# A change to a kernel

A Trainium2 kernel in raw Bass. Each change is traced through the code before it is run; then its result is given, and at the end why.

## The inputs

From the reference program:

~~~python
D_MODEL = 1024
BATCH = 1
SEQ = 256
DEPTH = 2
GRID_W = 64
CTX_LEN = 256
N_MIXERS = 2
N_POOL_GROUPS = 4
POOL_WINDOWS = (2, 4, 8, 16)
POOL_GROUP_DIM = D_MODEL // N_POOL_GROUPS
HEAD_DIM = 128
N_Q_HEADS = D_MODEL // HEAD_DIM
N_KV_HEADS = 2
Q_PER_KV = N_Q_HEADS // N_KV_HEADS
QKV_DIM = (N_Q_HEADS + 2 * N_KV_HEADS) * HEAD_DIM
ROPE_THETA = 10000.0
Q_BLOCK = 128
D_FF = 4 * D_MODEL
N_MOD = 6
EPS = 1e-6
N_POOL_LAYERS = (DEPTH + 1) // 2
N_ATTN_LAYERS = DEPTH // 2
DEPTH_2 = 4
N_MIXERS_2 = 3
HEAD_DIM_2 = 64
PLE_DIM = 256
D_FF_2 = 4 * D_MODEL
NORM_EPS = 1e-6
NEG_INF = -1e30
REL_BUCKETS = 32
REL_MAX_DIST = 128
REL_HEADS = D_MODEL // HEAD_DIM_2
DA_HEADS = D_MODEL // (2 * HEAD_DIM_2)
DA_IN = 3 * D_MODEL
NSA_HEADS = D_MODEL // HEAD_DIM_2
NSA_KV_GROUPS = 4
NSA_GROUP_SIZE = NSA_HEADS // NSA_KV_GROUPS
NSA_CMP_LEN = 32
NSA_CMP_STRIDE = 16
NSA_CMP_HIDDEN = 256
NSA_SEL_LEN = 64
NSA_TOP_N = 16
NSA_WINDOW = 512
NSA_Q_CHUNK = 64
NSA_FORCE_SCORE = 1e4
def setup_inputs(seed=0):
    out = dict(first_inputs(seed))
    for name, value in second_inputs(seed + 1).items():
        if name != "x":
            out[name + "_2"] = value
    return out
def setup_inputs(seed=0):
    import zlib
    import numpy as np
    out = dict(_drawn_inputs(seed))
    spreads = {}
    factors = {'g_q': 8.0, 'g_k': 8.0, 'da_subln_2': 3.255}
    for name, (base, spread) in spreads.items():
        noise = np.random.default_rng([zlib.crc32(name.encode()), seed]).standard_normal(out[name].shape)
        drawn = base * np.exp(spread * noise) if base else spread * noise
        out[name] = __import__('jax').numpy.asarray(drawn.astype(out[name].dtype))
    for name, factor in factors.items():
        out[name] = (out[name] * factor).astype(out[name].dtype)
    return out
~~~

## The kernel

This version passes the check below. Parts that the changes do not touch are left out, as marked.

~~~python
import math
from contextlib import ExitStack
import numpy as np
import concourse.bass as bass
from concourse import mybir
from concourse.alu_op_type import AluOpType as ALU
F32 = mybir.dt.float32
F32R = mybir.dt.float32r
ACT = mybir.ActivationFunctionType
AX = mybir.AxisListType
P = 128
D = 1024
KT = D // P
SEQ = 256
TT = SEQ // P
GRID_W = 64
# ... lines 17 to 19 left out
BUCKETS = 32
NEG8 = -8e30
CMP_LEN, CMP_STRIDE = 32, 16
N_CMP = (SEQ - CMP_LEN) // CMP_STRIDE + 1
NC = 16
# ... lines 25 to 30 stand in the diff
AHEAD = 2
def shape_constants():
    t = np.arange(SEQ)
    pool = np.zeros((len(WINDOWS), SEQ, SEQ), np.float32)
# ... lines 35 to 39 left out
    half = P // 2
    freq = np.power(np.float32(10000.0), -np.arange(0, half, 2, dtype=np.float32) / half)
    row, col = (t // GRID_W).astype(np.float32), (t % GRID_W).astype(np.float32)
# ... lines 43 to 67 left out
STEPS = {
# ... lines 69 to 75 left out
    "scalar_forgetting": ("forget_cols", "forget_steps"),
    "vector_preparation": ("cond_steps", "cond_split", "cond_padded", "sel_rows", "wp_lo", "diff_full0", "diff_full1", "bias_rows", "mod_parts", "mod_sum", "mod_cols", "pre_scale", "gate_gain", "cols_full", "diag_r", "diag", "diff_lo", "ple_lo", "ple_mixed"),
    "vector_layer1": ("rope_scaled", "rotate_swap", "rotate_cos", "rotated", "k1_rotated", "k1_ctx", "q1_rotated", "score1_top", "recip1"),
    "vector_sparse": ("blk_full", "blk_lo", "wg_hi", "wg_split", "gelu", "half_r", "gate_half", "spread_hid", "v_block", "cmp_bias", "cmp_biased", "cmp_max",
# ... lines 80 to 86 stand in the diff
class Ticks:
    def __init__(self, make):
        self.make, self.semaphores, self.count, self.value = make, {}, {}, {}
    def begin(self):
        self.count = {}
    def mark(self, signal, *key, by=1):
        name = SHARED.get(signal, signal)
        if name not in self.semaphores:
            self.semaphores[name] = self.make(name)
        self.count[name] = self.count.get(name, 0) + by
        self.value[(signal,) + key] = (self.semaphores[name], self.count[name])
        return self.semaphores[name], by
    def also(self, event, same):
        self.value[event] = self.value[same]
    def at(self, signal, *key):
        return self.value.get((signal,) + key, (None, 0))
# ... lines 103 to 110 left out
        self.engine, self.passed = engine, {}
    def wait_ge(self, semaphore, value):
        if self.passed.get(semaphore.name, 0) < value:
            self.passed[semaphore.name] = value
            self.engine.wait_ge(semaphore, value)
def view(base, offset, dims):
    return bass.AP(base.tensor, base.offset + offset, [list(base.ap[0])] + [list(d) for d in dims])
# ... lines 118 to 129 left out
def half(a, ch):
    return a[:, ch * 512:ch * 512 + 512]
def _build(nc, A, out, ctx):
    sb = lambda name, shape, dt=F32: ctx.enter_context(nc.sbuf_tensor(name, shape, dt))
    ticks = Ticks(lambda name: ctx.enter_context(nc.semaphore(name)))
    mark, at = ticks.mark, ticks.at
    twins = {}
    def with_twin(name, shape):
        with nc.sbuf_tensor(name, shape, F32) as full:
            pass
        parts = sb(name + "_split", shape, F32R)
# ... lines 141 to 144 left out
    raw = [with_twin(f"raw{i}", [P, CHUNK])[0] for i in range(RAW_SLOTS)]
    hi = [sb(f"hi{i}", [P, CHUNK], F32R) for i in range(HI_SLOTS)]
    x_rows = sb("x_rows", [P, TT, D])
    ctx_rows, _ = with_twin("ctx_rows", [P, TT, D])
# ... lines 149 to 155 stand in the diff
    diag = sb("diag", [P, 4, P])
    mod_select = sb("mod_select", [5, 2])
    sel_rows = sb("sel_rows", [5, 2, P])
    gqk = sb("gqk", [P, 2, P])
    r_row = sb("r_row", [P, SEQ])
    mask_src = sb("mask_src", [P, SEQ])
    wf_hi = sb("wf_hi", [P, 128], F32R)
    wg_hi = sb("wg_hi", [P, 384], F32R)
    head_row = sb("head_row", [P, 8])
    valid = sb("valid", [P, TT])
    cmp_bias = sb("cmp_bias", [P, 512])
# ... lines 167 to 171 left out
    bank = lambda i: psum[:, i, :]
    table_dram = nc.dram_tensor("bias_tiles", [16, P, SEQ], F32)
    cursor = [0]
    def scalars(n):
# ... lines 176 to 182 stand in the diff
    def plan_half_k(w, c0, c1):
        for c in range(c0, c1, 512):
            for k in range(2):
                plan.append(w[k * 512:(k + 1) * 512, c:c + 512].rearrange("(k p) n -> p k n", p=P))
    def plan_rows(w):
        for k in range(0, w.shape[0], 256):
            plan.append(w[k:k + 256, :].rearrange("(k p) n -> p k n", p=P))
    def plan_modulation(w, m):
        plan_half_k(w, m * D, m * D + D)
    def plan_mlp0(w1, w2, w_ada):
        halves = [(layer, m * D + ch * 512) for layer, m in MLP0_MODS for ch in range(2)]
        for q in range(QUARTERS):
            for n in range(4):
# ... lines 196 to 202 stand in the diff
                    plan.append(w2[r:r + 512, ch * 512:ch * 512 + 512].rearrange("(k p) n -> p k n", p=P))
    def plan_mlp(w1, w2):
        for q in range(QUARTERS + 1):
            if q < QUARTERS:
                plan_stationary(w1, q * D, q * D + D)
            if q > 0:
                plan_rows(w2[(q - 1) * D:q * D, :])
    MLP0_MODS = [(0, 5)] + [(1, m) for m in MOD_ORDER]
# ... lines 211 to 218 left out
    for i in range(4):
# ... lines 220 to 237 left out
        else:
            plan_half_k(A["fox_w_in_2"][0], 2 * D, 3 * D)
            plan_stationary(A["fox_w_in_2"][0], 0, 2 * D)
            plan_rows(A["fox_w_out_2"][0])
        plan.append(A["ple_w_2"][i].rearrange("(k p) n -> p k n", p=P))
        plan_mlp(A["mlp_w1_2"][i], A["mlp_w2_2"][i])
        plan_rows(A["ple_gate_w_2"][i])
    WIDE_FROM, WIDE_TO = 20, 20 + 60
    ahead = lambda n: AHEAD + 1 if WIDE_FROM <= n < WIDE_TO else AHEAD
    def chunk_parts(n):
# ... lines 248 to 253 stand in the diff
    cond_tanh = scalars(2 * KT).rearrange("p (k n) -> p k n", n=2)
    norm_scale = scalars(8)
    rms_scale, rms_parts = scalars(4), scalars(8)
    mod_cols = scalars(2 * 4 * KT * 2).rearrange("p (l m k n) -> p l m k n", l=2, m=4, k=KT)
# ... lines 258 to 387 left out
    def tensor_program(e, w):
        freed = [None] * 8
        chunk = [0]
        def mm(out_, lhs, rhs, start, stop):
            return e.matmul(out_, lhs, rhs, start=start, stop=stop, skip_group_check=True)
        def bank_wait(*banks):
            for b in banks:
                if freed[b]:
                    w.wait_ge(*at(*freed[b]))
# ... lines 397 to 400 left out
        def take():
            got = peek()
            chunk[0] += 1
            return got
        def turn_vectors(part, rows):
# ... lines 406 to 408 left out
            e.transpose(bank(0)[:, 0:rows], vector_rows[0:rows, :], ident[0:rows, 0:rows]).then_inc(*mark("vectors_turned", part))
            freed[0] = ("vector_cols", part)
        def half_modulation(layer, m, ch):
            for k_half in range(2):
                n, parts = take()
                w.wait_ge(*at("cond_split"))
                bank_wait(ch)
                for k in range(4):
                    for p, part in enumerate(parts):
                        last = k == 3 and p == 1
                        step = mm(bank(ch), cond[:, k_half * 4 + k, :], part[:, k, :], k_half == 0 and k == 0 and p == 0, k_half == 1 and last)
                step.then_inc(*mark("chunk_used", n))
            freed[ch] = ("mods_row", layer, m, ch)
        def mod_rows(signal, key, layer, m, slot, which, first_bank):
            for ch in range(2):
                w.wait_ge(*at("sel_rows", which))
# ... lines 425 to 439 stand in the diff
            for b in range(KT // 2):
                bk = first_bank + b
                bank_wait(bk)
                for j in range(2):
                    k = 2 * b + j
                    for t in range(TT):
                        w.wait_ge(*at("diag", key, t))
                        step = mm(bank(bk)[:, (2 * j + t) * P:(2 * j + t + 1) * P], rows[:, t, k * P:(k + 1) * P], diag[:, t, :], True, True)
# ... lines 448 to 459 left out
        def rows_product(cols, n_k, key, ready, first_bank=0, begin=True, end=True, first_k=0, second_tile=None):
# ... lines 461 to 466 left out
            for group in groups:
# ... lines 468 to 489 left out
                else:
                    step.then_inc(*mark("chunk_used", chunks[-1][0]))
# ... lines 492 to 505 left out
        def mlp(key, cols_key):
            for q in range(QUARTERS + 1):
                if q < QUARTERS:
                    for n in range(KT // 2):
# ... lines 510 to 515 left out
                        step.then_inc(*mark("chunk_used", c))
# ... lines 517 to 522 left out
        def pool_tokens(n):
            w.wait_ge(*at("at_pool"))
            for c in range(KT):
# ... lines 526 to 528 left out
                for t in range(TT):
                    w.wait_ge(*at("h_rows", 2 * n + t))
                    rows = h_row(2 * n + t)[:, c * P:(c + 1) * P]
# ... lines 532 to 554 left out
        def layer0_mixer():
# ... lines 556 to 569 left out
            mm(bank(3)[0:16, 0:BIAS_W], rel, onehot, True, True).then_inc(*mark("bias_product"))
# ... lines 571 to 585 left out
        def last_quarter():
            q, taken = QUARTERS - 1, []
            for pair in range(2):
                for ch in range(2):
                    for n in range(2):
# ... lines 591 to 604 left out
                        if pair == 1:
                            if n == 0:
                                step.then_inc(*mark("chunk_used", used))
                            else:
                                ticks.also(("chunk_used", used), ("y0", q, ch, 3))
        def layer0_mlp():
# ... lines 611 to 620 left out
            for q in range(QUARTERS):
                for n in range(KT // 2):
# ... lines 623 to 631 left out
                    ticks.also(("chunk_used", used), ("hid0_product", q, f))
                    if n < MLP0_HALVES[q]:
                        at_half = sum(MLP0_HALVES[:q]) + n
                        if at_half in (2, 3):
# ... lines 636 to 644 stand in the diff
                for ch in range(2):
                    for n in range(2):
                        used, parts = take()
                        for i in range(4):
                            if n == 0:
                                bank_wait(i)
                            for j in range(4):
                                w.wait_ge(*at("hid0", q, 4 * n + j))
                                for m, (lhs, rhs) in enumerate(three([c[:, 4 * n + j, i * P:(i + 1) * P] for c in (f0_h, f0_l)], [c[:, j, :] for c in parts])):
                                    step = mm(bank(i), lhs, rhs, n == 0 and j == 0 and m == 0, n == 1 and j == 3 and m == 2)
# ... lines 655 to 657 left out
                        if n == 0:
                            step.then_inc(*mark("chunk_used", used))
                        else:
                            ticks.also(("chunk_used", used), ("y0", q, ch, 3))
        def project(tiles, banks, chunks, cols_key, signal, *key):
            for i in tiles:
# ... lines 664 to 670 left out
                step.then_inc(*mark(signal, *key, i))
        def layer1_attention():
# ... lines 673 to 711 left out
            def scores(i):
# ... lines 713 to 716 left out
                mm(bank(bk), q1_cols[:, h, t * P:(t + 1) * P], k1_cols[:, h // (HQ // HKV), :], True, True).then_inc(*mark("score1", i))
# ... lines 718 to 726 left out
            def values(i):
# ... lines 728 to 732 left out
                w.wait_ge(*at("v1_rows", AT - 1))
                bank_wait(ok)
                for k in range(AT):
                    step = mm(bank(ok)[:, 0:SEQ], kv_rows[:, k, v * P:(v + 1) * P], p1_cols[:, h % 2, k, :], k == 0, k == AT - 1)
# ... lines 737 to 743 stand in the diff
            c, parts = take()
            bk = 4 + n % 4 if bk is None else bk
            bank_wait(bk)
            for j in range(2):
                step = hidden_tile(bank(bk)[:, j * SEQ:(j + 1) * SEQ], parts, (slim_h, slim_l), lambda b: ("cols", cols_key, b), j)
            step.then_inc(*mark("chunk_used", c))
            if (n == 1 and signal == "qk_cols") or (n == 0 and signal == "nsa_natural"):
# ... lines 751 to 782 left out
        def differential(i, a, cols_key, second_tile):
# ... lines 784 to 786 left out
            def scores(h):
                w.wait_ge(*at("qk_cols", i, 7))
                w.wait_ge(*at("q_zeros", i, 1))
# ... lines 790 to 834 left out
        def forgetting(i, cols_key, second_tile):
# ... lines 836 to 863 left out
            def scores(h):
# ... lines 865 to 867 left out
                w.wait_ge(*at("pad_ones", 3))
# ... lines 869 to 881 left out
            def values(h):
# ... lines 883 to 887 left out
                w.wait_ge(*at("v_zeros", i))
# ... lines 889 to 901 left out
        def make_v(b, first_bank, cols_key, second_tile=None):
# ... lines 903 to 915 left out
        def sparse(i, cols_key, second_tile):
# ... lines 917 to 919 left out
            def shift_tokens(b):
# ... lines 921 to 923 left out
                mm(bank(6 + b), swap, natural[b].rearrange("p m n -> p (m n)"), True, True).then_inc(*mark("swapped", b))
# ... lines 925 to 929 left out
            def swap_k(b):
                w.wait_ge(*at("nsa_k", b))
                bank_wait(6 + b)
                mm(bank(6 + b), swap, nsa_k[:, b, 0, :, :].rearrange("p m n -> p (m n)"), True, True).then_inc(*mark("k_swapped", b))
                freed[6 + b] = ("nsa_k_swapped", b)
            def hidden_product(b):
                for c in range(2):
# ... lines 937 to 943 left out
                    step.then_inc(*mark("chunk_used", used))
# ... lines 945 to 1059 left out
        for t in range(TT):
            w.wait_ge(*at("diag", "mlp1", t))
            for k in range(KT):
                if t == 0 and k % 2 == 0:
                    bank_wait(4 + k // 2)
                step = mm(bank(4 + k // 2)[:, (2 * (k % 2) + t) * P:(2 * (k % 2) + t + 1) * P], x_rows[:, t, k * P:(k + 1) * P], diag[:, t, :], True, True)
                if t == 1 and k % 2:
# ... lines 1067 to 1073 stand in the diff
        for i in range(4):
            turn_tile(f"mix{i}", X_BEFORE[i], 4, 0)
            second_tile = lambda: turn_tile(f"mix{i}", X_BEFORE[i], 4, 1)
            if i % 3 == 0:
# ... lines 1078 to 1104 left out
    def scalar_program(e, w):
        chunk, split = [0], [0]
        act = e.activation
        def split_to(n):
# ... lines 1109 to 1117 stand in the diff
            split_to(n + ahead(n))
            if not later:
                chunk[0] += 1
            return n
        def peek():
            split_to(chunk[0] + ahead(chunk[0]))
        spent = {}
        def spare_square(src, dst, halves, width, *event):
# ... lines 1126 to 1129 left out
            act(square_out[:, 512 * halves[0]:512 * halves[0] + width], src, ACT.Square, accum_out=dst).then_inc(*mark(*event))
        def square(src, dst, junk):
            return act(junk, src, ACT.Square, accum_out=dst)
        def vector_columns(part, lo, rows):
            w.wait_ge(*at("vectors_turned", part))
            act(vector_cols[:, lo:rows], bank(0)[:, lo:rows], ACT.Copy).then_inc(*mark("vector_cols", part))
        def half_modulation(layer, m, slot, ch, take=take):
            for k_half in range(2):
                n = take()
            w.wait_ge(*at("chunk_used", n))
            if (layer, m) in ROW_FREED:
                w.wait_ge(*at(*ROW_FREED[layer, m]))
            act(half(mods[0:4, slot, :], ch), bank(ch)[0:4, :], ACT.Copy).then_inc(*mark("mods_row", layer, m, ch))
# ... lines 1143 to 1146 left out
        def to_cols_squares(key, rows, x_key, i0, full, *ready):
            for r in ready:
                w.wait_ge(*at(*r))
            for t in range(TT):
                for ch in range(2):
                    w.wait_ge(*at("x", x_key, i0 + t, ch))
                square(rows[:, t, :], norm_scale[:, t:t + 1], full[:, :, t * P:(t + 1) * P]).then_inc(*mark("cols_square", key, t))
# ... lines 1154 to 1190 left out
        def mlp(key, before):
            w.wait_ge(*at(*before))
            c0 = chunk[0]
            for q in range(QUARTERS + 1):
                if q < QUARTERS:
                    hh, hl = hidden_parts(q)
                    for n in range(KT // 2):
# ... lines 1198 to 1200 left out
                        w.wait_ge(*at("chunk_used", c))
                        if q >= 2:
                            w.wait_ge(*at("chunk_used", c0 + 11 + 8 * (q - 2)))
# ... lines 1204 to 1210 left out
        def layer0_mixer():
# ... lines 1212 to 1214 left out
            def stats(n):
                rows, arrived = ((x_rows, "at_x"), (ctx_rows, "at_ctx"))[n]
                w.wait_ge(*at(arrived))
                for t in range(TT):
                    i = 2 * n + t
                    square(rows[:, t, :], stats0[:, i:i + 1], hcols[:, i * D:(i + 1) * D]).then_inc(*mark("square0", i))
# ... lines 1221 to 1225 left out
            def pooled_cols(n):
                w.wait_ge(*at("pre_scale", 0, 1, 1))
# ... lines 1228 to 1258 left out
            w.wait_ge(*at("wp_scaled"))
# ... lines 1260 to 1284 left out
            w.wait_ge(*at("diag", "mlp0.0", 1))
# ... lines 1286 to 1288 left out
        def layer0_mlp():
# ... lines 1290 to 1295 left out
            for q in range(QUARTERS):
                for n in range(KT // 2):
                    take()
                    for j in range(2):
# ... lines 1300 to 1303 left out
                        else:
                            w.wait_ge(*at("y0", q - 1, 1, 3))
                        act(twin(f0_l[:, f, :]), bank(4 + f % 4), ACT.Relu).then_inc(*mark("relu0", q, f))
                        w.wait_ge(*at("hid0_square", q, f))
# ... lines 1308 to 1314 stand in the diff
                    continue
                for ch in range(2):
                    for n in range(2):
                        take()
                        if n == 1 and q == 0:
                            for i in range(4):
                                w.wait_ge(*at("y0", q, ch, i))
                                act(half(y0_rows[:, i, :], ch), bank(i), ACT.Copy).then_inc(*mark("y0_first", ch, i))
        def layer1_attention():
# ... lines 1324 to 1329 left out
            def blocks(n):
                w.wait_ge(*at("mod_cols", 1, 0))
                w.wait_ge(*at("pre_scale", 1, 1, 1))
# ... lines 1333 to 1354 left out
            def query_scales(c):
                src, dst, ss = query_heads(c)
                head_scales(src, dst, ss, f"q1{c}", ("q1_normed", c))
            def turn_queries(c):
                w.wait_ge(*at("cols", "attn1.1", 3))
# ... lines 1360 to 1432 left out
        def wide_values(i, signal, dst, src):
            for ch in range(2):
                take()
                take()
                for t in range(TT):
                    w.wait_ge(*at("v_product", i, ch, t))
                    w.wait_ge(*at("root", f"mix{i}"))
                    act(dst(t, ch), src(2 * ch + t), ACT.Copy, scale=layer_r[i][:, t:t + 1]).then_inc(*mark(signal, i, ch, t))
# ... lines 1441 to 1513 left out
        def make_v(i, b, first_bank):
            take()
            for t in range(TT):
                w.wait_ge(*at("nsa_v_product", b, t))
                w.wait_ge(*at("root", f"mix{i}"))
                w.wait_ge(*at("v_zeros", i))
# ... lines 1520 to 1608 left out
        def mlp1_square(t):
            for ch in range(2):
                w.wait_ge(*at("x", "attn1", t, ch))
            square(x_rows[:, t, :], norm_scale[:, t:t + 1], full_scratch(SEQ)[:, :, t * P:(t + 1) * P]).then_inc(*mark("cols_square", "mlp1", t))
        tail_squares("attn1", 0, y_banks(0), lambda ch: ("y", "attn1", 0, ch))
        for ch in range(2):
            w.wait_ge(*at("y", "attn1", 1, ch))
# ... lines 1616 to 1619 left out
        w.wait_ge(*at("mod_cols", 1, 3))
        w.wait_ge(*at("pre_scale", 1, 3, 1))
# ... lines 1622 to 1629 left out
        for i in range(4):
# ... lines 1631 to 1641 left out
            for t in range(TT):
                turn_tile(f"mlp{i + 2}", column(f"n2_{i}"), 4 - y_first, t, ("y", f"mix{i}", 1, 1))
                for ch in range(2):
                    w.wait_ge(*at("ple_product", i, t, ch))
                    act(half(ple_y[:, t, :], ch), bank(y_first + 2 * t + ch), ACT.Copy).then_inc(*mark("ple_y", i, t, ch))
# ... lines 1647 to 1666 left out
    def vector_program(e, w):
        chunk, split = [0], [0]
        mult, add, subtract = ALU.mult, ALU.add, ALU.subtract
        def split_to(n):
# ... lines 1671 to 1676 stand in the diff
        def take(count=1):
            for _ in range(count):
                n = chunk[0]
                split_to(n + ahead(n))
                chunk[0] += 1
            return n
        def tail(key, i, x, y, gain, junk, x_before, gain_ready, between=None):
            for ch in range(2):
                w.wait_ge(*at("tail_square", key, i, ch))
                w.wait_ge(*at(*gain_ready))
                e.tensor_tensor(half(junk, ch), half(y, ch), half(gain, ch), mult).then_inc(*mark("tail_gain", key, i, ch))
            if between:
                between()
            for ch in range(2):
# ... lines 1691 to 1693 left out
                e.scalar_tensor_tensor(half(x, ch), half(junk, ch), rms_scale[:, i:i + 1], half(x, ch), mult, add).then_inc(*mark("x", key, i, ch))
        def add_y(key, slot, x_key, gain_ready, first_bank=0, between=None):
# ... lines 1696 to 1703 left out
        def to_cols_diagonal(key):
            for t in range(TT):
                w.wait_ge(*at("cols_root", key, t))
                w.wait_ge(*at("at_ident"))
                e.tensor_scalar(diag[:, t, :], ident[:, :], norm_scale[:, t:t + 1], None, mult).then_inc(*mark("diag", key, t))
        def to_cols_low(key, hi_cols, lo_cols, full):
            layer, scale, shift, n = COLS_MODS[key]
            def scaled(b):
                w.wait_ge(*at("cols_turned", key, b))
                w.wait_ge(*at("mod_cols", layer, shift + shift // 2))
                w.wait_ge(*at("pre_scale", layer, scale, 1))
# ... lines 1715 to 1727 left out
        def turn_tile(key, gain, first_bank, t, bs=range(KT // 2)):
# ... lines 1729 to 1741 left out
        def add_and_turn(key, slot, x_key, gain_ready, cols_key, cols_gain, cols_bank, first_bank=0):
# ... lines 1743 to 1745 left out
        def mlp(key):
            for q in range(QUARTERS + 1):
                if q < QUARTERS:
                    hh, hl = hidden_parts(q)
                    for n in range(KT // 2):
# ... lines 1751 to 1753 left out
                        e.tensor_tensor(full, psum[:, 4 + 2 * (n % 2):6 + 2 * (n % 2), 0:SEQ], full, add).then_inc(*mark("hid_sum", key, q, n))
# ... lines 1755 to 1757 left out
                        chunk[0] += 1
# ... lines 1759 to 1762 left out
        def mod_to_cols(layer, m, dst):
            w.wait_ge(*at("mod_turned", layer, m))
            e.tensor_copy(mod_parts, bank(2)[:, 0:5 * KT]).then_inc(*mark("mod_parts", layer, m))
            w.wait_ge(*at("mod_parts", layer, m))
# ... lines 1767 to 1777 stand in the diff
            e.tensor_tensor(gains[:, slot, :], view(bank(first_bank), 0, [[1, D]]), gains[:, slot, :], mult).then_inc(*mark("gate_gain", key, n))
        def layer0_mixer():
            def diff_full(n, c):
                ts = slice(n * SEQ, (n + 1) * SEQ)
                w.wait_ge(*at("pooled_cols", n, c))
                w.wait_ge(*at("mod_cols", 0, 0))
                w.wait_ge(*at("at_poolsum"))
                for k in (c - 1, c):
                    step = e.scalar_tensor_tensor(pooled[:, k, ts], pool_sum[:, k // 2, :], mod_cols[:, 0, 0, k, n:n + 1], pooled[:, k, ts], mult, add)
# ... lines 1787 to 1798 left out
            w.wait_ge(*at("cond_zeros"))
            w.wait_ge(*at("cond_tanh"))
            e.tensor_copy(cond[:, :, 4:P], view(cond_pad, 2, [[4, KT], [0, P - 4]])).then_inc(*mark("cond_padded"))
            e.scalar_tensor_tensor(cond_full, cond_tanh, 1.0, cond_in, add, mult).then_inc(*mark("cond_steps", 0))
            w.wait_ge(*at("cond_steps", 0))
            e.tensor_scalar(cond_full, cond_full, 0.5, None, mult).then_inc(*mark("cond_steps", 1))
            w.wait_ge(*at("cond_steps", 1))
            e.tensor_copy(cond[:, :, 0:2], cond_full).then_inc(*mark("cond_steps", 2))
            w.wait_ge(*at("cond_steps", 2))
            e.tensor_tensor(cond[:, :, 2:4], cond_full, cond[:, :, 0:2].bitcast(F32), subtract).then_inc(*mark("cond_split"))
            w.wait_ge(*at("at_modsel"))
            for n in range(2):
                e.tensor_copy(sel_rows[:, n, :], mod_select[:, n:n + 1].broadcast_to([5, P])).then_inc(*mark("sel_rows", n))
# ... lines 1812 to 1826 left out
            e.scalar_tensor_tensor(by_dist, bank(3)[0:16, 0:BIAS_W], 8.0, mask_row, mult, add).then_inc(*mark("bias_rows"))
# ... lines 1828 to 1851 left out
        def sum_pair(pair, chs=(0, 1)):
            q = QUARTERS - 1
            for ch in chs:
                for i in (2 * pair, 2 * pair + 1):
# ... lines 1856 to 1858 left out
                    e.tensor_tensor(seg, bank(4 * pair + 2 * ch + i % 2), seg, add).then_inc(*mark("y0_sum", q, ch, i))
        def layer0_mlp():
# ... lines 1861 to 1865 left out
            for q in range(QUARTERS):
                for n in range(KT // 2):
# ... lines 1868 to 1875 left out
                    if n < MLP0_HALVES[q]:
                        at_half = sum(MLP0_HALVES[:q]) + n
                        if at_half in (2, 3):
                            gate_gain("mlp0", at_half - 2, at_half - 2, 2, (f"at_gain{at_half - 2}", "mlp0", at_half - 2))
# ... lines 1880 to 1886 stand in the diff
                if q == QUARTERS - 1:
                    split_to(chunk[0] + 3)
                    chunk[0] += 4
                    sum_pair(0)
                    continue
                for ch in range(2):
                    for n in range(2):
                        take()
                        if n == 1 and q > 0:
                            for i in range(4):
# ... lines 1897 to 1902 left out
                                e.tensor_tensor(seg, bank(i), seg, add).then_inc(*mark("y0_sum", q, ch, i))
# ... lines 1904 to 1922 left out
        def layer1_attention():
# ... lines 1924 to 1927 left out
            def diagonal(n):
                w.wait_ge(*at("cols_turned", "attn1.0" if n else "mlp0.1", 3))
# ... lines 1930 to 1996 left out
        def turn_scales(i):
            w.wait_ge(*at("root", f"mix{i}"))
            w.wait_ge(*at("cols_turned", "mlp1", 3))
            if i:
                w.wait_ge(*at("r_turned", i - 1, 1))
            for t in range(TT):
                e.tensor_copy(diag[:, t, :], layer_r[i][:, t:t + 1].broadcast_to([P, P])).then_inc(*mark("diag_r", i, t))
        def columns_product(i, signal, key, dst, used, first=False):
# ... lines 2005 to 2008 left out
            w.wait_ge(*at("chunk_used", n))
            w.wait_ge(*at("r_row", i))
            bk = used
            e.tensor_tensor(dst, bank(bk).rearrange("p (k n) -> p k n", k=2), view(r_row[:, :], 0, [[0, 2], [1, SEQ]]), mult).then_inc(*mark(signal, *key))
# ... lines 2013 to 2033 left out
        def padded_queries(i, n):
# ... lines 2035 to 2037 left out
            w.wait_ge(*at("chunk_used", chunk[0] - 1))
# ... lines 2039 to 2052 left out
        def differential(i, a):
# ... lines 2054 to 2061 left out
            e.tensor_reduce(lam[:, 0:2], pairs(0), AX.X, add).then_inc(*mark("lam_sums", i))
# ... lines 2063 to 2065 left out
            e.tensor_scalar(lam[:, 2:3], lam[:, 2:3], -lam_init, None, add).then_inc(*mark("lam", i))
# ... lines 2067 to 2088 left out
            def sub_norm(part):
                ss = da_squares[a][part]
                w.wait_ge(*at("da_square", i, part, 1))
                e.tensor_reduce(ss, view(da_sq, 0, [[P, 8], [1, P]]), AX.X, add).then_inc(*mark("da_squares", i, part))
# ... lines 2093 to 2128 left out
        def forgetting(i):
            def padded_product(n):
# ... lines 2131 to 2133 left out
                dst, m = (fox_q, fox_k)[n // 4], n % 4
                w.wait_ge(*at("chunk_used", chunk[0] - 1))
# ... lines 2136 to 2165 left out
            def scores(h):
                e_out = fox_e[h % 4]
                w.wait_ge(*at("score", i, h))
                w.wait_ge(*at("mask"))
# ... lines 2170 to 2193 left out
        def sparse(i):
# ... lines 2195 to 2197 left out
            def window_blocks(b):
                w.wait_ge(*at("blk_zeros", b))
# ... lines 2200 to 2207 left out
            def gelu(b):
# ... lines 2209 to 2214 left out
                e.scalar_tensor_tensor(v, v, 0.044715, u, mult, add).then_inc(*mark("gelu", b, 2))
                w.wait_ge(*at("gelu_tanh", b))
                e.scalar_tensor_tensor(v, v, 1.0, u, add, mult).then_inc(*mark("gelu", b, 3))
# ... lines 2218 to 2233 left out
            e.tensor_scalar(g_rows, g_rows, 1.0, 0.5, add, mult).then_inc(*mark("gate_half"))
# ... lines 2235 to 2240 left out
            w.wait_ge(*at("cmp_bias_zero"))
# ... lines 2242 to 2248 left out
            for par in range(2):
                heads = lambda a: view(a, par * NC, [[256, TT], [2 * NC, 8], [1, NC]])
                e.tensor_tensor(heads(s_cmp), view(bank(6 + par), 0, [[P, TT], [NC, 8], [1, NC]]), heads(bc), add).then_inc(*mark("cmp_biased", par))
# ... lines 2252 to 2264 left out
            e.tensor_reduce(s32, by_head(p_cmp), AX.X, add).then_inc(*mark("cmp_steps", 0))
# ... lines 2266 to 2309 left out
        def mlp1_diagonal(t):
            w.wait_ge(*at("cols_turned", "attn1.1", 3))
            w.wait_ge(*at("cols_root", "mlp1", t))
            e.tensor_scalar(diag[:, t, :], ident[:, :], norm_scale[:, t:t + 1], None, mult).then_inc(*mark("diag", "mlp1", t))
# ... lines 2314 to 2320 left out
        for i in range(4):
# ... lines 2322 to 2336 left out
            for t in range(TT):
                if t == 1:
                    take()
                for ch in range(2):
# ... lines 2341 to 2343 left out
                    e.scalar_tensor_tensor(th, th, 1.0, half(ple_y[:, t, :], ch), add, mult).then_inc(*mark("ple_mixed", i, t, ch))
# ... lines 2345 to 2347 left out
                    e.scalar_tensor_tensor(x, th, 0.5, x, mult, add).then_inc(*mark("x", f"ple{i}", t, ch))
# ... lines 2349 to 2351 left out
    def gpsimd_program(e, w):
        def load(signal, key, out_, in_):
            e.dma_start(out_, in_, allow_slow_non_contiguous=True).then_inc(*mark(signal, *key, by=16))
        def row_gain(key, slot, vector):
            load(f"at_gain{slot}", key, gains[:, slot, :], vector.rearrange("(a d) -> a d", a=1).broadcast_to([P, D]))
        def inverse_root(sums, n, width, key, signal="root"):
            e.tensor_scalar(sums, sums, 1.0 / n, EPS, ALU.mult, ALU.add).then_inc(*mark("mean", *key))
            w.wait_ge(*at("mean", *key))
            return e.tensor_tensor(sums, sums, minus_half[:, 0:width], ALU.pow)
# ... lines 2361 to 2367 stand in the diff
                w.wait_ge(*at("tail_square", key, i, ch))
            if key in TAIL_BEFORE:
                w.wait_ge(*at("x", TAIL_BEFORE[key], i, 1))
            e.tensor_tensor(ss, rms_parts[:, 2 * i:2 * i + 1], rms_parts[:, 2 * i + 1:2 * i + 2], ALU.add).then_inc(*mark("tail_sum", key, i))
# ... lines 2372 to 2375 left out
            step = inverse_root(ss, D, 1, (key, i))
# ... lines 2377 to 2386 left out
        def to_cols(key):
            for t in range(TT):
                w.wait_ge(*at("cols_square", key, t))
                inverse_root(norm_scale[:, t:t + 1], D, 1, (key, t)).then_inc(*mark("cols_root", key, t))
        def rms(key, r):
            w.wait_ge(*at("rms_square", key, 1))
            inverse_root(r, D, TT, (key,)).then_inc(*mark("root", key))
        load("at_ctx", (), ctx_rows[:, :, :], A["ctx"][0].rearrange("(t p) d -> p t d", p=P))
# ... lines 2395 to 2400 stand in the diff
        for n in range(2):
            for i in (2 * n, 2 * n + 1):
                w.wait_ge(*at("square0", i))
            inverse_root(stats0[:, 2 * n:2 * n + 2], D, 2, ("stats0", n)).then_inc(*mark("root", "stats0", n))
        w.wait_ge(*at("loaded0", 5))
        load("at_wp", (), wp_full, A["w_pool"][0].rearrange("g (k p) n -> p (g k) n", p=P))
        load("at_pscale", (), pool_scale, A["pool_scale"][0:1, :].broadcast_to([P, D]))
        load("at_poolsum", (), pool_sum, A["k_poolsum"].rearrange("a (g n) -> a g n", g=4).broadcast_to([P, 4, SEQ]))
        load("at_onehot", (), onehot, A["k_onehot"])
# ... lines 2410 to 2415 left out
        e.tensor_tensor(wp_full, wp_full, view(pool_scale, 0, [[256, 4], [0, 2], [1, 256]]), ALU.mult).then_inc(*mark("wp_scaled"))
# ... lines 2417 to 2428 left out
        to_cols("mlp0.1")
        for slot, layer, m, ch in HALVES:
            if ch == 0:
                b_ada(layer, m, slot)
# ... lines 2433 to 2438 stand in the diff
        load("at_gq", (), gqk[:, 0, :], A["g_q"][0:1, :].broadcast_to([P, P]))
        load("at_gk", (), gqk[:, 1, :], A["g_k"][0:1, :].broadcast_to([P, P]))
        for i in range(4):
            load("at_rope", (i,), rope[:, i, :, :], A["k_cos"] if i % 2 == 0 else A["k_sin"])
        tail("mlp0", 2)
        tail("mlp0", 3)
        to_cols("attn1.1")
# ... lines 2446 to 2457 left out
        def mlp1_root(t):
            w.wait_ge(*at("cols_square", "mlp1", t))
            inverse_root(norm_scale[:, t:t + 1], D, 1, ("mlp1", t)).then_inc(*mark("cols_root", "mlp1", t))
# ... lines 2461 to 2466 left out
        e.memset(mask_src[:, :], 0.0).then_inc(*mark("mask_zero"))
        w.wait_ge(*at("mask_zero"))
        e.affine_select(out=mask_src[:, :], in_=mask_src[:, :], compare_op=ALU.is_ge, fill=NEG8, base=P, pattern=[[-1, SEQ]], channel_multiplier=1).then_inc(*mark("mask"))
# ... lines 2470 to 2472 left out
        def prepare(i):
            for t in range(TT):
                w.wait_ge(*at("x", "mlp1" if i == 0 else f"mlp{i + 1}", t, 1))
# ... lines 2476 to 2478 left out
            elif i == 1:
# ... lines 2480 to 2489 left out
                e.memset(nsa_v[:, :, :, :, :], 0.0).then_inc(*mark("v_zeros", i))
                e.memset(cmp_bias[:, :], NEG8).then_inc(*mark("cmp_bias_zero"))
            else:
# ... lines 2493 to 2495 left out
                for par in range(2):
                    for n, pad in enumerate((fox_q, fox_k)):
                        if par + n:
                            w.wait_ge(*at("pad_zeros", 2 * par + n - 1))
                        e.memset(pad[empty(par), par, :, :], 0.0).then_inc(*mark("pad_zeros", 2 * par + n))
                for par in range(2):
                    for n, pad in enumerate((fox_q, fox_k)):
                        w.wait_ge(*(at("pad_ones", 2 * par + n - 1) if par + n else at("pad_zeros", 3)))
                        rows = slice(empty(par).start, empty(par).start + 2)
                        e.memset(pad[rows, par, :, :], 1.0).then_inc(*mark("pad_ones", 2 * par + n))
        a = 0
        for i in range(4):
# ... lines 2508 to 2516 left out
            if i % 3 == 0:
                for c in range(2):
                    w.wait_ge(*(at("q_zeros", i, 0) if c else at("root", f"mix{i}")))
                    e.memset(da_q[c][HALF - HALF * c:P - HALF * c, :, :], 0.0).then_inc(*mark("q_zeros", i, c))
# ... lines 2521 to 2526 left out
            elif i == 1:
                e.memset(ctx_rows[:, 1, :], 0.0).then_inc(*mark("blk_zeros", 0))
                w.wait_ge(*at("cmp_hidden", 0))
                e.memset(ctx_rows[:, 1, :], 0.0).then_inc(*mark("blk_zeros", 1))
            else:
                w.wait_ge(*at("pad_ones", 3))
                e.memset(fox_v[:, :, :, HALF:P], 0.0).then_inc(*mark("v_zeros", i))
                for par in range(2):
                    for n, pad in enumerate((fox_k, fox_q)):
                        w.wait_ge(*at("fox_decay", n))
                        w.wait_ge(*at("pad_ones", 2 * par + 1 - n))
# ... lines 2538 to 2550 left out
    def sync_program(e, w):
        def load_chunk(n):
            if n >= RAW_SLOTS:
                w.wait_ge(*at("chunk_used", n - RAW_SLOTS))
            dst = raw[n % RAW_SLOTS][:, :].rearrange("p (k n) -> p k n", k=plan[n].shape[1])
            e.dma_start(dst, plan[n], allow_slow_non_contiguous=True).then_inc(*mark(f"loaded{n % RAW_SLOTS}", n, by=16))
# ... lines 2557 to 2561 left out
        e.dma_start(ident[:, :], A["k_ident"]).then_inc(*mark("at_ident", by=16))
# ... lines 2563 to 2575 left out
    for program in programs:
# ... lines 2577 to 2579 left out
    for decorate, program in zip((block.sync, block.gpsimd, block.scalar, block.vector, block.tensor), programs):
        decorate(lambda e, program=program: program(e, Waits(e)))
# ... lines 2582 to 2599 left out
~~~

## The check

Each version is built for the chip and then run in the instruction-level simulator with its race detector on. The run must end, and the outputs must be finite and agree with the reference within bounds. A version can fail by a data race, a semaphore race, a deadlock, NaN or inf, wrong values, a read of memory that it has not written, or a refusal by the build. The simulator fills memory that was never written with NaN and refuses most reads of bytes that still belong to an earlier tile.

## Change 1, to the kernel above

~~~diff
--- before.py
+++ after.py
@@ -25,6 +25,7 @@
 BIAS_W = 384
 CHUNK = 2048
 MOD_ORDER = (0, 1, 3, 4, 2, 5)
+SOLO = tuple((1, m) for m in (2, 3, 4, 5))
 QUARTERS = 4
 RAW_SLOTS = 5
 HI_SLOTS = 4
@@ -80,7 +81,7 @@
                       "cmp_less_max", "cmp_steps", "cmp_normed", "nsa_natural", "nsa_q", "nsa_k", "nsa_gated"),
     "vector_differential": ("lam_steps", "lam_sums", "lam", "sub_gain", "da_squares", "da_root", "da_sums", "da_normed", "recip_lam", "da_scaled"),
     "vector_forgetting": ("wf_hi", "wf_split", "forget_z", "log_forget", "fox_decay", "recip"),
-    "pool_preparation": ("cond_zeros", "wp_scaled", "pad_zeros", "q_zeros", "pad_ones", "minus_half", "mask_zero", "mask", "v_zeros", "blk_zeros", "cmp_bias_zero"),
+    "pool_preparation": ("solo_sum", "ones", "row_zeros", "cond_zeros", "wp_scaled", "pad_zeros", "q_zeros", "pad_ones", "minus_half", "mask_zero", "mask", "v_zeros", "blk_zeros", "cmp_bias_zero"),
     "pool_root": ("tail_root", "mean", "root", "cols_root", "r_square", "r_fourth", "tail_sum", "tail_scaled", "tail_pow"),
 }
 SHARED = {signal: name for name, signals in STEPS.items() for signal in signals}
@@ -149,7 +150,7 @@
     hcols, _ = with_twin("hcols", [P, 8192])
     work, _ = with_twin("work", [P, 12288])
     gains = sb("gains", [P, 2, D])
-    mods = sb("mods", [5, 2, D])
+    mods = sb("mods", [P, 2, D])
     ident = sb("ident", [P, P])
     small = sb("small", [P, 1024])
     square_out = sb("square_out", [P, D])[:, :]
@@ -176,7 +177,7 @@
         cursor[0] += n
         assert cursor[0] <= 1024
         return small[:, cursor[0] - n:cursor[0]]
-    plan = []
+    plan, solo = [], set()
     def plan_stationary(w, c0, c1):
         for c in range(c0, c1, 256):
             plan.append(w[:, c:c + 256].rearrange("(k p) n -> p k n", p=P))
@@ -196,7 +197,12 @@
                 plan_stationary(w1, q * D + n * 256, q * D + n * 256 + 256)
                 if n < MLP0_HALVES[q]:
                     layer, c = halves.pop(0)
-                    plan_half_k(w_ada[layer], c, c + 512)
+                    if (layer, c // D) in SOLO:
+                        for r in range(c % D, c % D + 512, 256):
+                            solo.add(len(plan))
+                            plan.append(w_ada[layer][r:r + 256, c // D * D:c // D * D + D].rearrange("(k p) n -> p k n", p=P))
+                    else:
+                        plan_half_k(w_ada[layer], c, c + 512)
             for ch in range(2):
                 for k in range(2):
                     r = q * D + k * 512
@@ -248,6 +254,14 @@
         k = plan[n].shape[1]
         shaped = lambda a: a.rearrange("p (k n) -> p k n", k=k)
         return shaped(hi[n % HI_SLOTS][:, :]), shaped(twin(raw[n % RAW_SLOTS][:, :]))
+    solo_order = sorted(solo)
+    solo_chunk = lambda m, i: solo_order[4 * [n for l, n in MLP0_MODS if (l, n) in SOLO].index(m) + i]
+    def hi_slot_before(n):
+        n -= HI_SLOTS
+        while n in solo:
+            n -= HI_SLOTS
+        return n
+    ones = diag[:, 2, :]
     minus_half = scalars(32)
     cond_pad = scalars(4 * KT).rearrange("p (k n) -> p k n", n=4)
     cond_full = cond_pad[:, :, 0:2]
@@ -425,15 +439,30 @@
                 w.wait_ge(*at(f"at_b_ada{slot}", layer, m))
                 w.wait_ge(*at("mods_row", layer, m, ch))
                 bank_wait(first_bank + ch)
-                step = mm(bank(first_bank + ch), sel_rows[:, which, :], half(mods[:, slot, :], ch), True, True)
+                step = mm(bank(first_bank + ch), sel_rows[:, which, :], half(mods[0:5, slot, :], ch), True, True)
             step.then_inc(*mark(signal, *key))
+        def solo_rows(signal, key, m, slot, first_bank):
+            w.wait_ge(*at("ones"))
+            w.wait_ge(*at("solo_sum", m, KT - 1))
+            for ch in range(2):
+                bank_wait(first_bank + ch)
+                step = mm(bank(first_bank + ch), ones, half(mods[:, slot, :], ch), True, True)
+            step.then_inc(*mark(signal, *key))
+        def solo_to_cols(m, slot):
+            w.wait_ge(*at("ones"))
+            w.wait_ge(*at("solo_sum", m, KT - 1))
+            bank_wait(2)
+            for k in range(KT):
+                step = mm(bank(2)[:, 2 * k:2 * k + 2], mods[:, slot, k * P:(k + 1) * P], ones[:, 0:2], True, True)
+            step.then_inc(*mark("mod_turned", 1, m))
+            freed[2] = ("mod_cols", 1, m)
         def mod_to_cols(layer, m, slot):
             w.wait_ge(*at(f"at_b_ada{slot}", layer, m))
             for ch in range(2):
                 w.wait_ge(*at("mods_row", layer, m, ch))
             bank_wait(2)
             for k in range(KT):
-                step = e.transpose(bank(2)[:, 5 * k:5 * k + 5], mods[:, slot, k * P:(k + 1) * P], ident[0:5, 0:5])
+                step = e.transpose(bank(2)[:, 5 * k:5 * k + 5], mods[0:5, slot, k * P:(k + 1) * P], ident[0:5, 0:5])
             step.then_inc(*mark("mod_turned", layer, m))
             freed[2] = ("mod_cols", layer, m)
         def to_cols(key, rows, first_bank):
@@ -636,9 +665,12 @@
                             gate("mlp0", at_half - 2, 5, 1)
                         if at_half in COLS_AFTER:
                             slot, m = COLS_AFTER[at_half]
-                            mod_to_cols(1, m, slot)
+                            (solo_to_cols if (1, m) in SOLO else lambda m, slot: mod_to_cols(1, m, slot))(m, slot)
                         _, layer, m, ch = HALVES[at_half]
-                        half_modulation(layer, m, ch)
+                        if (layer, m) in SOLO:
+                            chunk[0] += 2
+                        else:
+                            half_modulation(layer, m, ch)
                 if q == QUARTERS - 1:
                     last_quarter()
                     continue
@@ -737,7 +769,7 @@
                 step.then_inc(*mark("o1", h))
                 freed[ok] = ("o1_lo", h)
             pipelined(units, scores, None, None, turn, None, values)
-            mod_rows("gate_rows", ("attn1", 0), 1, 2, 0, 0, 6)
+            solo_rows("gate_rows", ("attn1", 0), 2, 0, 6)
             freed[6] = freed[7] = ("gate_gain", "attn1", 0)
             rows_product((slim_h, slim_l), KT, "attn1", lambda n: ("o1_lo", HQ - 1))
         def columns_product(i, signal, key, cols_key, n, bk=None):
@@ -1067,7 +1099,7 @@
                     step.then_inc(*mark("cols_turned", "mlp1", k // 2))
                     freed[4 + k // 2] = ("cols_full" if k // 2 % 2 else "cols_hi", "mlp1", k // 2)
             if t == 0:
-                mod_rows("gate_rows", ("mlp1", 0), 1, 5, 1, 0, 0)
+                solo_rows("gate_rows", ("mlp1", 0), 5, 1, 0)
                 freed[0] = freed[1] = ("gate_gain", "mlp1", 0)
         mlp("mlp1", "mlp1")
         a = 0
@@ -1109,9 +1141,11 @@
             while split[0] <= min(n, len(plan) - 1):
                 c = split[0]
                 split[0] += 1
+                if c in solo:
+                    continue
                 w.wait_ge(*at(f"loaded{c % RAW_SLOTS}", c))
                 if c >= HI_SLOTS:
-                    w.wait_ge(*at("chunk_used", c - HI_SLOTS))
+                    w.wait_ge(*at("chunk_used", hi_slot_before(c)))
                 act(hi[c % HI_SLOTS][:, :], raw[c % RAW_SLOTS][:, :], ACT.Copy).then_inc(*mark("chunk_hi", c))
         def take(later=0):
             n = chunk[0] + later
@@ -1308,7 +1342,11 @@
                         act(f0_h[:, f, :], twin(f0_l[:, f, :]), ACT.Copy).then_inc(*mark("hid0_hi", q, f))
                     if n < MLP0_HALVES[q]:
                         slot, layer, m, ch = HALVES[sum(MLP0_HALVES[:q]) + n]
-                        half_modulation(layer, m, slot, ch)
+                        if (layer, m) in SOLO:
+                            take()
+                            take()
+                        else:
+                            half_modulation(layer, m, slot, ch)
                 if q == QUARTERS - 1:
                     split_to(chunk[0] + 3)
                     chunk[0] += 4
@@ -1671,6 +1709,8 @@
             while split[0] <= min(n, len(plan) - 1):
                 c = split[0]
                 split[0] += 1
+                if c in solo:
+                    continue
                 h, r = hi[c % HI_SLOTS][:, :], raw[c % RAW_SLOTS][:, :]
                 w.wait_ge(*at("chunk_hi", c))
                 e.tensor_tensor(twin(r), r, h.bitcast(F32), subtract).then_inc(*mark("chunk_lo", c))
@@ -1767,11 +1807,16 @@
             e.tensor_tensor(dst, view(mod_parts, 0, [[5, KT], [1, 2]]), view(mod_parts, 2, [[5, KT], [1, 2]]), add).then_inc(*mark("mod_sum", layer, m))
             w.wait_ge(*at("mod_sum", layer, m))
             e.tensor_tensor(dst, dst, view(mod_parts, 4, [[5, KT], [0, 2]]), add).then_inc(*mark("mod_cols", layer, m))
+        def solo_to_cols(m, dst):
+            w.wait_ge(*at("mod_turned", 1, m))
+            e.tensor_copy(dst[:, :, 0], view(bank(2), 0, [[2, KT]])).then_inc(*mark("mod_cols", 1, m))
         def pre_scale(layer, place, m, gain):
-            for n in range(2):
+            for n in range(1 if (layer, m) in SOLO else 2):
                 w.wait_ge(*at("mod_cols", layer, m))
                 w.wait_ge(*at("vector_cols", 1))
                 e.scalar_tensor_tensor(mod_cols[:, layer, place, :, n], mod_cols[:, layer, place, :, n], 1.0, gain, add, mult).then_inc(*mark("pre_scale", layer, place, n))
+            if (layer, m) in SOLO:
+                ticks.also(("pre_scale", layer, place, 1), ("pre_scale", layer, place, 0))
         def gate_gain(key, n, slot, first_bank, arrived):
             w.wait_ge(*at("gate_rows", key, n))
             w.wait_ge(*at(*arrived))
@@ -1880,7 +1925,10 @@
                         if at_half in COLS_AFTER:
                             _, m = COLS_AFTER[at_half]
                             place = m if m < 2 else m - 1
-                            mod_to_cols(1, m, mod_cols[:, 1, place, :, :])
+                            if (1, m) in SOLO:
+                                solo_to_cols(m, mod_cols[:, 1, place, :, :])
+                            else:
+                                mod_to_cols(1, m, mod_cols[:, 1, place, :, :])
                             if m in (1, 4):
                                 pre_scale(1, place, m, column("mix1" if m == 1 else "mlp1"))
                         take(2)
@@ -2361,7 +2409,24 @@
         def b_ada(layer, m, slot):
             if (layer, m) in ROW_FREED:
                 w.wait_ge(*at(*ROW_FREED[layer, m]))
-            load(f"at_b_ada{slot}", (layer, m), mods[4:5, slot, :], A["b_ada"][layer:layer + 1, m * D:(m + 1) * D])
+            row = 4
+            if (layer, m) in SOLO:
+                row = 0
+                e.memset(mods[:, slot, :], 0.0).then_inc(*mark("row_zeros", m))
+                w.wait_ge(*at("row_zeros", m))
+            load(f"at_b_ada{slot}", (layer, m), mods[row:row + 1, slot, :], A["b_ada"][layer:layer + 1, m * D:(m + 1) * D])
+        def solo_half(m, slot, ch):
+            for i in range(2):
+                n = solo_chunk(m, 2 * ch + i)
+                w.wait_ge(*at(f"loaded{n % RAW_SLOTS}", n))
+                w.wait_ge(*at(f"at_b_ada{slot}", 1, m))
+                rows = raw[n % RAW_SLOTS][:, :].rearrange("p (k n) -> p k n", k=2)
+                for j in range(2):
+                    k = 4 * ch + 2 * i + j
+                    if k:
+                        w.wait_ge(*at("solo_sum", m, k - 1))
+                    e.scalar_tensor_tensor(mods[:, slot, :], rows[:, j, :], cond_full[:, k, 0:1], mods[:, slot, :], ALU.mult, ALU.add).then_inc(*mark("solo_sum", m, k))
+                ticks.also(("chunk_used", n), ("solo_sum", m, k))
         def tail(key, i, unscaled=None):
             ss = rms_scale[:, i:i + 1]
             for ch in range(2):
@@ -2395,6 +2460,7 @@
         load("at_pool", (), pool_m, A["k_pool"])
         e.memset(cond_pad, 0.0).then_inc(*mark("cond_zeros"))
         e.memset(minus_half, -0.5).then_inc(*mark("minus_half"))
+        e.memset(ones, 1.0).then_inc(*mark("ones"))
         b_ada(0, 1, 0)
         b_ada(0, 0, 1)
         w.wait_ge(*at("minus_half"))
@@ -2433,6 +2499,8 @@
             if (layer, m, ch) == (0, 5, 0):
                 w.wait_ge(*at("bias_rows"))
                 load("at_table", (), table_dram.ap(), view(by_dist, P - 1, [[-1, P], [1, SEQ]]))
+            if (layer, m) in SOLO:
+                solo_half(m, slot, ch)
         tail("mlp0", 0)
         tail("mlp0", 1)
         to_cols("attn1.0")
~~~

### Trace

1. Hunks in order.
   - `SOLO` names (1,2..5).
   - `STEPS` puts `solo_sum`, `ones` and `row_zeros` on the `pool_preparation` semaphore.
   - `mods` grows from 5 to 128 partitions.
   - `plan` gains `solo` chunks holding 256 rows by 1024 columns.
   - `solo_chunk`, `hi_slot_before` and `ones = diag[:, 2, :]` appear.
   - Tensor: `mods[0:5]`, `solo_rows`, `solo_to_cols` (bank 2), two chunks skipped per solo half, and gates at banks 6/7 and 0/1.
   - Scalar: the split skips solo chunks, waits on `hi_slot_before(c)`, and takes twice instead of copying rows.
   - Vector: the split skips, `solo_to_cols` copies one column, and `pre_scale` does one column.
   - Pool: memset, bias into row 0, `solo_half`, `ones` memset.

2. Space. `mods` keeps 2·1024·4 = 8192 bytes per partition. A tensor on fewer partitions already reserves those bytes on all 128, so growth is zero. `ones` lies inside `diag`.

3. Chunk contents. For (1,3) ch 0, `c = 3072`, so r = 0, 256 and columns are 3072:4096. For ch 1, `c = 3584`, so r = 512, 768 with `c // D * D = 3072`. Each is [128, 2, 1024] = 2048 elements, one `CHUNK`. `MOD_ORDER` gives solo order 3, 4, 2, 5, and `solo_chunk(4, 0)` is `solo_order[4]`, the first chunk of m=4. In `solo_half`, ch 1, i 1, j 1 gives k = 7, rows 896..1023, matching the chunk. The plan still has two chunks per half, so `chunk[0] += 2` on Tensor, two `take()` on Scalar and `take(2)` on Vector agree.

4. Is `cond_full[:, k, 0:1]` final when Pool reads it? `solo_half` has no direct wait on it. The same Pool loop earlier executes `w.wait_ge(*at("bias_rows"))` at (0,5,0). `bias_rows` and `cond_steps` share `vector_preparation`, and Vector marks `cond_steps` 1 before `bias_rows`. The value awaited therefore covers the silu result; the later copies only read it.

5. Raw slots. Pool waits on `loaded{n % 5}` for n and reads the raw F32 view, which Vector never turns into a low part because of `if c in solo: continue`. Sync loads n+5 after `at("chunk_used", n)`, aliased by `ticks.also` to the second `solo_sum` of that chunk. Both reads precede that count, since j=1 waits for j=0. A solo load over an older ordinary chunk still waits for Tensor's count.

6. High slots. A chunk c now follows possibly skipped chunks. `hi_slot_before` walks c-4, c-8 and so on until an ordinary chunk, the last true owner of `hi[c % 4]`, whose use Tensor has marked. The first solo chunk comes long after the start, so the index does not go negative. Tensor never calls `take` on a solo chunk, so no absent `chunk_hi` or `chunk_lo` is awaited.

7. Accumulator rows. `b_ada` waits on `ROW_FREED`, memsets 128 partitions, waits on `row_zeros`, then loads bias into row 0. `solo_half` waits on `at_b_ada{slot}` and then on each preceding `solo_sum`. Trips: k=0 follows the DMA; k=4 (ch 1) waits for k=3; k=7 is last. Consecutive Pool instructions are not a barrier by themselves, but these have completion waits. The `ROW_FREED` table is left out; the old Scalar writer relied on it through the same lookup, and row writes precede the turn that frees the slot.

8. Could Pool now deadlock? Say half 10 (m=2) waits for the turn of m=3. Sync is then held from chunk h10a+5. Scalar needs that chunk only when its current chunk is h10a+2 or later, having finished its work before half 10. If Tensor turns m=3 at half 10 or earlier, its needs are all earlier chunks, so the loop opens. `COLS_AFTER` is left out; the old Scalar copy at half 10 also waited on `ROW_FREED` before continuing. No printed line closes a cycle. Pool reaches `tail("mlp0", 0)` only after half 13, and that half needs no tail result.

9. PSUM. Skipping a solo half leaves `freed[0]` and `freed[1]` at the previous event rather than `mods_row`. The next w2 group calls `bank_wait(i)` at n = 0 and so still waits for it. `solo_to_cols` calls `bank_wait(2)` and sets `freed[2]` to `mod_cols`, which Vector marks on its copy. Eight start/stop products in one bank clear bits, not data, and none accumulates later, so earlier pairs survive. The gate products keep their bank waits and `gate_gain` release.

10. Values. `mods[:, slot, kP:(k+1)P]` as lhsT against `ones[:, 0:2]` gives the partition sum in both columns, including bias once from row 0. Vector reads with step 2, count 8, matching `2 * k`. `ones.T @ mods` gives the same row on all partitions, which is the gate for condition 0. Both operands are F32. Column n=1 of m 3 and 4 is no longer written; `mlp1` turns only `x_rows`, and `pre_scale` reads only n=0 and aliases the event for n=1. The inner body of `scaled` is left out.

11. Does anything overwrite `diag[:, 2, :]`? Printed writers, `to_cols_diagonal`, `mlp1_diagonal` and `turn_scales`, use t in 0..1. `diagonal(n)` waits for an earlier turn before each n, which suggests reuse of slots 0 and 1; its body is left out. The memset precedes the `ones` mark and Tensor waits on it.

12. Pool legality. `scalar_tensor_tensor` takes SBUF F32 tensors and a [P, 1] F32 scalar, touching no PSUM. The Trainium skill, in its GPSIMD Engine Reference, forbids PSUM and rates elementwise work slower; it does not list this instruction for Pool. All operands begin at partition 0.

13. Semaphores. Every printed `pool_preparation` increment comes from Pool, so one engine drives it. The bias loads use `at_b_ada{slot}`, and Pool waits for the solo one before that slot's next. Old Scalar waits on `chunk_used` that vanished guarded the row copy; `f0_l` reuse keeps its own wait on `y0`, and high slots keep step 6.

14. Weighing. No printed line yields a fault. The riskiest new access is Pool reading raw chunks while Sync refills them, closed by `ticks.also(("chunk_used", n), ("solo_sum", m, k))`. Residual doubt sits in unseen users of `diag[:, 2, :]` and in Pool's acceptance of the three-operand instruction. The forecast is a pass.

Verdict before the run: it passes the check (chance of passing: 77 in 100).

### Result

The version was refused by the build.

~~~text
ValueError: I-820: Engine Pool is invalid for TensorScalarPtr instruction. Must be DVE. A scalar_tensor_tensor runs only on the Vector engine (DVE), and the compiler refuses the program. Use nc.vector.scalar_tensor_tensor
  line 2649, in _build: decorate(lambda e, program=program: program(e, Waits(e)))
  line 2649, in <lambda>: decorate(lambda e, program=program: program(e, Waits(e)))
  line 2503, in gpsimd_program: solo_half(m, slot, ch)
  line 2428, in solo_half: e.scalar_tensor_tensor(mods[:, slot, :], rows[:, j, :], cond_full[:, k, 0:1], mods[:, slot, :], ALU.mult, ALU.add).then_inc(*mark("solo_sum", m, k))
~~~

## Trying a fix

Steps 12 and 14 left Pool's acceptance of the three-operand instruction in doubt. I-820 confirms that doubt at line 2428, `e.scalar_tensor_tensor` in `solo_half`, reached from line 2503. Pool needs a two-operand product, then a sum, with completion waits between them.

~~~diff
--- before.py
+++ after.py
@@ -82,5 +82,5 @@
     "vector_differential": ("lam_steps", "lam_sums", "lam", "sub_gain", "da_squares", "da_root", "da_sums", "da_normed", "recip_lam", "da_scaled"),
     "vector_forgetting": ("wf_hi", "wf_split", "forget_z", "log_forget", "fox_decay", "recip"),
-    "pool_preparation": ("solo_sum", "ones", "row_zeros", "cond_zeros", "wp_scaled", "pad_zeros", "q_zeros", "pad_ones", "minus_half", "mask_zero", "mask", "v_zeros", "blk_zeros", "cmp_bias_zero"),
+    "pool_preparation": ("solo_product", "solo_sum", "ones", "row_zeros", "cond_zeros", "wp_scaled", "pad_zeros", "q_zeros", "pad_ones", "minus_half", "mask_zero", "mask", "v_zeros", "blk_zeros", "cmp_bias_zero"),
     "pool_root": ("tail_root", "mean", "root", "cols_root", "r_square", "r_fourth", "tail_sum", "tail_scaled", "tail_pow"),
 }
@@ -2422,9 +2422,14 @@
                 w.wait_ge(*at(f"at_b_ada{slot}", 1, m))
                 rows = raw[n % RAW_SLOTS][:, :].rearrange("p (k n) -> p k n", k=2)
+                first = 4 * ch + 2 * i
+                if first:
+                    w.wait_ge(*at("solo_sum", m, first - 1))
+                e.tensor_tensor(rows, rows, view(cond_pad, 4 * first, [[4, 2], [0, D]]), ALU.mult).then_inc(*mark("solo_product", m, first))
+                w.wait_ge(*at("solo_product", m, first))
                 for j in range(2):
-                    k = 4 * ch + 2 * i + j
-                    if k:
+                    k = first + j
+                    if j:
                         w.wait_ge(*at("solo_sum", m, k - 1))
-                    e.scalar_tensor_tensor(mods[:, slot, :], rows[:, j, :], cond_full[:, k, 0:1], mods[:, slot, :], ALU.mult, ALU.add).then_inc(*mark("solo_sum", m, k))
+                    e.tensor_tensor(mods[:, slot, :], mods[:, slot, :], rows[:, j, :], ALU.add).then_inc(*mark("solo_sum", m, k))
                 ticks.also(("chunk_used", n), ("solo_sum", m, k))
         def tail(key, i, unscaled=None):
~~~

Pool already runs `tensor_tensor` with a zero-step operand for `wp_scaled`. The product overwrites only the raw chunk, which Scalar and Vector skip and Sync refills after the second `solo_sum`; no space is added. `view(cond_pad, 4 * first, ...)` picks condition 0 of the two row blocks. The build stopped before simulation, so a hidden fault could remain: another writer of `diag[:, 2, :]`, a left-out `ROW_FREED` entry, or a deadlock. A pass is somewhat more likely than not. Chance of passing: 62 in 100.

The patched version passed the check.

The check accepts the product and the sum on Pool, so the patch cures the refusal and keeps the solo accumulation; no run was made on a chip. The product touches neither `mods` nor the earlier chunk, so its data do not need the wait for `solo_sum` of `first - 1`. Both signals count on `pool_preparation`, and Sync's wait for the earlier chunk's `chunk_used` counts that sum. On Pool the product's increment comes after the sum's, so that it cannot stand in for it. `solo_half` holds the one printed Pool call of this kind.

## Why change 1 failed

The rule is the message's own: a `scalar_tensor_tensor` runs on the Vector engine alone. `solo_half` is defined in `gpsimd_program`, so its `e` is Pool, and operand memory, dtype and start partition play no part. Before the change every printed call of that method stood in `vector_program`, which kept the kernel clear of the rule.

On a chip. The build refuses this version, so no program exists and nothing reaches a chip.

The trace in hindsight. Step 12 went wrong. It looked at the right line, but let the absence of a listed prohibition stand as legality. It checked memory, dtype and start partition, while whether the engine has the operation stayed open. Step 14 carried this as "residual doubt" and still forecast a pass; its "No printed line yields a fault" is false, since the added `e.scalar_tensor_tensor` line in `solo_half` does.

The printed code gave a warning, though not a proof. The printed Pool arithmetic in `gpsimd_program` before the change uses `e.tensor_scalar` and `e.tensor_tensor`, besides `e.memset` and `e.affine_select`. The added line was thus the first fused three-operand call printed for that engine.

The recounts of steps 3 and 8 hold: the order 3, 4, 2, 5, `solo_order[4]`, and half 10 as m=2. The waits of steps 4, 5 and 7 stand as printed and are kept by the patched version. Its pass also bears out, for the check, the use of `diag[:, 2, :]` that step 11 could not settle.

To carry over. When a change puts arithmetic on Pool, check each new method name against what Pool can issue, apart from memory, dtype and partitions. A fused `scalar_tensor_tensor` is Vector-only; on Pool it can be split, as here, into two `tensor_tensor` instructions, the first with the scalar as a zero-step operand, and a wait between them.
